# A change to a kernel

A Trainium2 kernel in Tile for eight cores. Each change is traced through the code before it is run; then its result is given, and at the end why.

## The inputs

From the reference program:

~~~python
D_MODEL = 1024
BATCH = 1
SEQ = 1024
DEPTH = 1
SSM_GROUP = 16
SSM_WIDTH = D_MODEL // 2
SSM_GROUPS = SSM_WIDTH // SSM_GROUP
SSM_STATE = 64
CONV_WIDTH = D_MODEL
CONV_K = 3
D_FF = 4 * D_MODEL
NORM_EPS = 1e-6
DT_MIN = 1e-3
DT_MAX = 1e-1
SPLIT_SIZES = (SSM_WIDTH, CONV_WIDTH, CONV_WIDTH, CONV_WIDTH, D_MODEL, D_MODEL)
IN_COLS = sum(SPLIT_SIZES)
SPLIT_POINTS = tuple(int(v) for v in np.cumsum(SPLIT_SIZES)[:-1])
kernel_name = "hybrid_s5_shortconv_gated_block"
~~~

The reference program's inputs, by name, type and shape, before any split over the cores:

~~~text
x: bfloat16 [1, 1024, 1024]
norm_mix_g: bfloat16 [1, 1024]
w_in: bfloat16 [1, 1024, 5632]
b_in: bfloat16 [1, 5632]
lam_re: bfloat16 [1, 32, 64]
lam_im: bfloat16 [1, 32, 64]
log_dt: bfloat16 [1, 32]
ssm_b_re: bfloat16 [1, 32, 64, 16]
ssm_b_im: bfloat16 [1, 32, 64, 16]
ssm_c_re: bfloat16 [1, 32, 16, 64]
ssm_c_im: bfloat16 [1, 32, 16, 64]
ssm_d: bfloat16 [1, 512]
w_glu_a: bfloat16 [1, 512, 1024]
w_glu_b: bfloat16 [1, 512, 1024]
conv_w: bfloat16 [1, 3, 1024]
conv_b: bfloat16 [1, 1024]
w_conv_out: bfloat16 [1, 1024, 1024]
w_out: bfloat16 [1, 1024, 1024]
norm_mlp_g: bfloat16 [1, 1024]
w_ff1: bfloat16 [1, 1024, 4096]
w_ff2: bfloat16 [1, 4096, 1024]
norm_final_g: bfloat16 [1024]
~~~

## The kernel

This version passes the check below. Parts that the changes do not touch are left out, as marked.

~~~python
import contextlib
import concourse.bass as bass
import concourse.tile as tile
from concourse import mybir
from concourse.libnrt import (
    PhysicalAddress,
    get_dma_mask_from_physical,
    logical_to_physical_core_id,
)
from concourse.masks import make_identity
BF = mybir.dt.bfloat16
F32 = mybir.dt.float32
AF = mybir.ActivationFunctionType
OP = mybir.AluOpType
POOL = mybir.EngineType.Pool
ORDERED = {mybir.EngineType.PE, mybir.EngineType.Activation, mybir.EngineType.DVE, POOL}
EPS = 1e-6
MAGIC = 12582912.0
TWO_PI = 6.283185307179586
KEEP = {
    "x_own", "cols", "g_fin", "w_ga", "w_gb", "w_co", "w_o", "w_f1", "x_tl", "pairs", "z_mine", "z_all",
    "c_mine", "c_all", "g_mine", "g_all", "xg", "ident", "sqrt_eps", "colt",
}
def input_shard_spec():
    every = ("core_a", "core_b", "hbm")
    return {
# ... lines 27 to 38 left out
    }
def _peer(arm, rank):
    lg = arm.logical - arm.logical % 8 + rank
    phys = logical_to_physical_core_id(lg, arm.node_id_4, trn_type="TRN2")
    pa = PhysicalAddress.from_phys(phys)
    return pa, get_dma_mask_from_physical(arm.pa.phys, phys)
def kernel(tc: tile.TileContext, ins: dict, outs: list) -> None:
    nc = tc.nc
    out = outs[0]
    v, s, g, te, sy = nc.vector, nc.scalar, nc.gpsimd, nc.tensor, nc.sync
    pid = sy.partition_id()
    with (
        tc.tile_pool(name="sb", bufs=1) as sb,
        tc.tile_pool(name="ps", bufs=1, space=bass.MemoryType.PSUM) as pp,
        contextlib.ExitStack() as early_stack,
    ):
        early = early_stack.enter_context(tc.tile_pool(name="early", bufs=1))
        def T(name, shape, dt=BF):
            return (sb if name in KEEP else early).tile(shape, dt, name=name)
        def PS(tag, shape, dt, bufs):
            return pp.tile(shape, dt, name=tag, tag=tag, bufs=bufs)
        fl = lambda t: t[:].rearrange("p a b c -> p (a b c)")
        f3 = lambda t: t.rearrange("p a b -> p (a b)")
        small = lambda name: T(name, [128, 4], F32)
        x_nat = T("x_nat", [128, 8, 1024])
        w_in = T("w_in", [128, 8, 704])
        rows = T("rows", [16, 128])
        rowt = T("rowt", [21, 128])
        ldt = T("ldt", [128, 4])
        cnat = T("cnat", [64, 2, 2, 64])
        ynat = T("ynat", [128, 2, 4, 16])
        b_u = T("b_u", [1, 64])
        x_own = T("x_own", [128, 1, 1024])
        x_tl = T("x_tl", [128, 4, 256])
        g_fin = T("g_fin", [128, 256])
        w_ga = T("w_ga", [128, 4, 1024])
# ... lines 75 to 77 left out
        w_f1 = T("w_f1", [128, 8, 2048])
# ... lines 79 to 82 left out
        g_mine = T("g_mine", [128, 2, 8, 128])
        g_all = T("g_all", [128, 8, 2, 128])
        cols = T("cols", [128, 16], F32)
        colt = T("colt", [128, 21], F32)
        g_mix = lambda k: cols[:, k : k + 1]
        lam_re, lam_im = cols[:, 8:12], cols[:, 12:16]
        tcol = lambda i: colt[:, i : i + 1]
        xT = T("xT", [128, 8, 8, 128])
        sq = T("sq", [128, 1024])
# ... lines 92 to 94 left out
        warm = T("warm", [128, 512])
        ident = T("ident", [128, 128])
        pw_exp = T("pw_exp", [128, 4], F32)
        preload = T("preload", [128, 1], F32)
        ones = T("ones", [1, 128])
        pairs = T("pairs", [128, 128], F32)
        sqrt_eps = T("sqrt_eps", [128, 1], F32)
        V0, V1, V2, V3, V4, V5, V6, V7, NK = 0, 9, 18, 26, 34, 42, 50, 51, 52
        kv = T("kv", [128, NK], F32)
        ph = T("ph", [128, NK], F32)
        cidx = T("cidx", [128, 128], F32)
        ph2 = T("ph2", [128, 2], F32)
# ... lines 107 to 109 left out
        skip = T("skip", [128, 4, 128])
        W2PI = 6.28317
        xsrc = ins["x"][0].rearrange("(c t) d -> c t d", t=8)
        wsrc = ins["w_in"][0].rearrange("(k p) f -> p k f", p=128)
        def load_x(e, t, n=1):
            e.dma_start(out=x_nat[:, t : t + n, :], in_=xsrc[:, t : t + n, :])
        def load_rows(e, dst, src):
            e.dma_start(out=dst, in_=src)
        for i, nm in enumerate(("lam_re", "lam_im")):
            s.dma_start(
                out=rows[8 + 4 * i : 12 + 4 * i, :].rearrange("g (h n) -> g h n", h=2),
                in_=ins[nm][0].unsqueeze(1).to_broadcast([4, 2, 64]),
            )
        load_x(s, 1)
        load_x(sy, 0)
        sy.dma_start(out=ldt[:], in_=ins["log_dt"][0].partition_broadcast(128))
        sy.dma_start(out=rows[0:8, :], in_=ins["norm_mix_g"][0].rearrange("(k p) -> k p", p=128))
        load_x(sy, 2, 2)
        load_x(sy, 4, 2)
        load_x(sy, 6, 2)
        sy.dma_start(out=w_in[:, :, 448:704], in_=wsrc[:, :, bass.ds(pid * 256 + 3584, 256)])
        for i, bn in enumerate(("ssm_b_re", "ssm_b_im")):
            for h in range(2):
                sy.dma_start(out=ynat[64 * h : 64 * h + 64, i, :, :], in_=ins[bn][0].rearrange("g n c -> n g c"))
        for i, cn in enumerate(("ssm_c_re", "ssm_c_im")):
            sy.dma_start(
                out=cnat[:, i, :, :],
                in_=ins[cn][0].rearrange("g c n -> (g c) n").unsqueeze(1).to_broadcast([64, 2, 64]),
            )
        sy.dma_start(out=w_in[:, :, 0:64], in_=wsrc[:, :, bass.ds(pid * 64, 64)])
        sy.dma_start(out=b_u[:], in_=ins["b_in"][0:1, bass.ds(pid * 64, 64)])
        sy.dma_start(
            out=rowt[11:13, :],
            in_=ins["b_in"][0, 3584:5632].rearrange("(r i p) -> i r p", i=2, p=128)[:, bass.ds(pid, 1), :],
        )
# ... lines 145 to 152 left out
        sy.dma_start(out=rowt[0:8, :], in_=ins["norm_mlp_g"][0].rearrange("(k p) -> k p", p=128))
        sy.dma_start(out=rowt[13:16, :], in_=ins["conv_w"][0])
        sy.dma_start(out=rowt[16:17, :], in_=ins["conv_b"][:, :])
        for i, base in ((1, 1536), (2, 2560), (0, 512)):
# ... lines 157 to 160 left out
        sy.dma_start(out=x_own[:], in_=xsrc[:, bass.ds(pid, 1), :])
        for dst, name in ((w_gb, "w_glu_b"), (w_ga, "w_glu_a")):
# ... lines 163 to 172 left out
        for dst, name, n in ((w_co, "w_conv_out", 8), (w_o, "w_out", 8)):
            src = ins[name][0].rearrange("(k p) d -> p k d", p=128)
            for k in range(n):
                sy.dma_start(out=dst[:, k, :], in_=src[:, k, :])
        src = ins["w_ff1"][0].rearrange("(k p) f -> p k f", p=128)
        for q in range(2):
            for k in range(8):
                sy.dma_start(out=w_f1[:, k, 1024 * q : 1024 * q + 1024], in_=src[:, k, 1024 * q : 1024 * q + 1024])
        def square_act(t):
            s.activation(sq[:], x_nat[:, t, :], AF.Square, accum_out=ssq[:, t : t + 1])
        def square_dve(t):
            v.scalar_tensor_tensor(out=sq2[:], in0=x_nat[:, t, :], scalar=1.0, in1=x_nat[:, t, :], op0=OP.mult, op1=OP.mult, accum_out=ssq[:, t : t + 1])
        def invert(t):
            a = slice(t, t + 2)
            v.tensor_scalar(out=rstd[:, a], in0=ssq[:, a], scalar1=1.0 / 1024, scalar2=EPS, op0=OP.mult, op1=OP.add)
            g.tensor_tensor(out=rstd[:, a], in0=rstd[:, a], in1=pw_exp[:, 0:2], op=OP.pow)
        def scale(t):
            v.tensor_scalar(out=x_nat[:, t, :], in0=x_nat[:, t, :], scalar1=rstd[:, t : t + 1], scalar2=None, op0=OP.mult)
        def flip(half, k, on_act):
            t0 = 4 * half
            pt = PS("tp", [128, 4, 128], BF, 3)
            for j in range(4):
                te.transpose(pt[:, j, :], x_nat[:, t0 + j, 128 * k : 128 * k + 128], ident[:])
            if on_act:
                s.activation(xT[:, k, t0 : t0 + 4, :], pt[:], AF.Copy, scale=g_mix(k))
            else:
                v.tensor_scalar(out=xT[:, k, t0 : t0 + 4, :], in0=pt[:], scalar1=g_mix(k), scalar2=None, op0=OP.mult)
        def project(half, col):
            ps = PS("mm", [128, 512], F32, 5)
            for k in range(8):
                te.matmul(ps[:], w_in[:, k, col : col + 128], xT[:, k, 4 * half : 4 * half + 4, :], start=k == 0, stop=k == 7)
            return ps
        p4 = lambda ps: ps[:].rearrange("p (t c) -> p t c", t=4)
        def gate(ps, half, i):
            s.activation(g_mine[:, i, 4 * half : 4 * half + 4, :], p4(ps), AF.Sigmoid, bias=tcol(11 + i))
        cg = T("cg", [128, 8, 128])
        cb_ = T("cbg", [128, 8, 128])
        halves = [slice(0, 4), slice(4, 8)]
        def conv_gate(half):
            ps = project(half, 64 + 128)
            s.activation(cg[:, halves[half], :], p4(ps), AF.Identity, bias=tcol(9))
        def conv_value(half):
            ps = project(half, 64 + 256)
            v.scalar_tensor_tensor(out=vbuf[:, 2 + 4 * half : 6 + 4 * half, :], in0=p4(ps), scalar=tcol(10), in1=cg[:, halves[half], :], op0=OP.add, op1=OP.mult)
        def conv_out_gate(half):
            ps = project(half, 64)
            s.activation(cb_[:, halves[half], :], p4(ps), AF.Identity, bias=tcol(8))
        dt_t, lrdt, theta, turns = small("dt_t"), small("lrdt"), small("theta"), small("turns")
        f1, f8, f8r, rho = small("f1"), small("f8"), small("f8r"), small("rho")
        den, dn2 = small("den"), small("dn2")
        cyc = T("cyc", [128, 4, NK], F32)
        cyr = T("cyr", [128, 4, NK], F32)
        ex = T("ex", [128, 4, NK], F32)
        pwr = T("pwr", [128, 4, NK], F32)
        base = T("base", [128, 4, 128], F32)
        rot = T("rot", [128, 2, 4, 128], F32)
# ... lines 229 to 233 left out
        er = T("er", [128, 4, 2], F32)
        q = T("q", [128, 4, 2], F32)
        q2 = T("q2", [128, 4, 2], F32)
        bb = T("bb", [128, 2, 4, 16], F32)
        bt = T("bt", [128, 2, 4, 16], F32)
        C1, C2 = 6.28125, 0.0019350051879882812
        C3 = TWO_PI - C1 - C2
        pair_of = lambda t: t.unsqueeze(2).to_broadcast([128, 4, 2])
        per_col = lambda t: t[:].unsqueeze(2).to_broadcast([128, 4, NK])
        per_group = lambda t: t[:].unsqueeze(1).to_broadcast([128, 4, NK])
        def ts(o, i, a, op0, b=None, op1=None):
            if op1 is None:
                v.tensor_scalar(out=o, in0=i, scalar1=a, scalar2=None, op0=op0)
            else:
                v.tensor_scalar(out=o, in0=i, scalar1=a, scalar2=b, op0=op0, op1=op1)
        def reduce_angle(c):
            v.scalar_tensor_tensor(out=theta[:], in0=turns[:], scalar=-c, in1=theta[:], op0=OP.mult, op1=OP.add)
        def rot_fraction(i):
            v.scalar_tensor_tensor(out=rot[:, i], in0=rot[:, i], scalar=-MAGIC, in1=base[:], op0=OP.add, op1=OP.subtract)
        def rot_sine(i):
            s.activation(rot[:, i], rot[:, i], AF.Sin, scale=-W2PI, bias=rb[:, i : i + 1])
        def cmul(e, out_t, n, x1, x2, v1, v2, tag):
            t1 = early.tile([128, 4, n, 16], F32, name=tag + "1", tag=tag + "1", bufs=1)
            t2 = early.tile([128, 4, n, 16], F32, name=tag + "2", tag=tag + "2", bufs=1)
            for tt, xx, vi in ((t1, x1, v1), (t2, x2, v2)):
                a = xx.unsqueeze(2).to_broadcast([128, 4, n, 16])
                b = pwr[:, :, vi : vi + n].unsqueeze(3).to_broadcast([128, 4, n, 16])
                e.tensor_tensor(out=tt[:], in0=a, in1=b, op=OP.mult)
            e.tensor_tensor(out=fl(out_t), in0=fl(t1), in1=fl(t2), op=OP.add)
        def warm_up(n):
            for _ in range(n):
                te.matmul(psw_[:], warm[:, 0:128], warm[:], start=True, stop=True)
# ... lines 266 to 269 left out
        ) as cc, tc.manual_schedule(engines=ORDERED):
# ... lines 271 to 288 left out
            ts(rb[:], ph2[:], W2PI, OP.mult)
            v.memset(zwin[:], 0.0)
            v.memset(vbuf[:, 0:2, 0:1], 0.0)
            v.memset(ones[:], 1.0)
            v.memset(sqrt_eps[:], EPS)
            psw_ = PS("mm", [128, 512], F32, 5)
            warm_up(8)
            s.activation(preload[:], pw_exp[:, 0:1], AF.Exp)
# ... lines 297 to 299 left out
            for n in range(1, 4):
                v.tensor_copy(pairs[:, 32 * n : 32 * n + 32], pairs[:, 0:32])
            square_act(0)
            s.activation(dt_t[:], ldt[:], AF.Exp)
            square_dve(1)
            invert(0)
            psr = PS("tp", [128, 16], BF, 3)
            te.transpose(psr[:], rows[:], ident[0:16, 0:16])
            v.tensor_copy(cols[:], psr[:])
            warm_up(9)
            v.tensor_tensor(out=theta[:], in0=lam_im, in1=dt_t[:], op=OP.mult)
            v.tensor_tensor(out=lrdt[:], in0=lam_re, in1=dt_t[:], op=OP.mult)
            ts(turns[:], theta[:], 1.0 / TWO_PI, OP.mult, MAGIC, OP.add)
            square_act(2)
            square_dve(3)
            invert(2)
            scale(0)
            ts(turns[:], turns[:], -MAGIC, OP.add)
            scale(1)
            reduce_angle(C1)
            square_act(4)
            scale(2)
            reduce_angle(C2)
            scale(3)
            reduce_angle(C3)
            square_act(5)
            flip(0, 0, False)
            ts(f1[:], theta[:], 1.0 / TWO_PI, OP.mult, -0.5, OP.max)
            flip(0, 1, True)
            flip(0, 2, False)
            ts(f1[:], f1[:], 0.5, OP.min, 8.0, OP.mult)
            invert(4)
            flip(0, 3, True)
            flip(0, 4, False)
            ts(f8r[:], f1[:], MAGIC, OP.add)
            flip(0, 5, False)
            ts(f8r[:], f8r[:], -MAGIC, OP.add)
            flip(0, 6, True)
            flip(0, 7, False)
            v.tensor_sub(f8[:], f1[:], f8r[:])
            ts(f1[:], f1[:], 0.125, OP.mult)
            pga = [project(0, 448), project(0, 576)]
            g.tensor_tensor(
                out=base[:],
                in0=f8[:].unsqueeze(2).to_broadcast([128, 4, 128]),
                in1=cidx[:].unsqueeze(1).to_broadcast([128, 4, 128]),
                op=OP.mult,
            )
            scale(4)
            scale(5)
            square_act(6)
            square_dve(7)
            invert(6)
            g.tensor_scalar(out=rot[:, 0], in0=base[:], scalar1=ph2[:, 0:1], scalar2=MAGIC, op0=OP.add, op1=OP.add)
            v.tensor_tensor(out=ex[:], in0=per_col(lrdt), in1=per_group(kv), op=OP.mult)
            v.tensor_tensor(out=cyc[:], in0=per_col(f1), in1=per_group(kv), op=OP.mult)
            s.activation(rho[:], lrdt[:], AF.Exp, scale=8.0)
            s.activation(ex[:], ex[:], AF.Exp)
            scale(6)
            v.tensor_tensor(out=cyc[:], in0=cyc[:], in1=per_group(ph), op=OP.add)
            scale(7)
            ts(cyr[:], cyc[:], MAGIC, OP.add)
            v.scalar_tensor_tensor(out=cyc[:], in0=cyr[:], scalar=-MAGIC, in1=cyc[:], op0=OP.add, op1=OP.subtract)
            s.activation(cyc[:], cyc[:], AF.Sin, scale=-6.2831845)
            g.tensor_scalar(out=rot[:, 1], in0=base[:], scalar1=ph2[:, 1:2], scalar2=MAGIC, op0=OP.add, op1=OP.add)
            v.tensor_tensor(out=den[:], in0=lam_re, in1=lam_re, op=OP.mult)
            v.tensor_tensor(out=dn2[:], in0=lam_im, in1=lam_im, op=OP.mult)
            flip(1, 0, False)
            v.tensor_tensor(out=den[:], in0=den[:], in1=dn2[:], op=OP.add)
            flip(1, 1, True)
            v.tensor_tensor(out=pwr[:], in0=cyc[:], in1=ex[:], op=OP.mult)
            flip(1, 2, False)
            v.reciprocal(den[:], den[:])
            ts(pwr[:, :, V6 : V6 + 1], pwr[:, :, V6 : V6 + 1], -1.0, OP.add)
            flip(1, 3, True)
            flip(1, 4, False)
            v.tensor_tensor(out=er[:], in0=pwr[:, :, V6 : V6 + 2], in1=pair_of(den[:]), op=OP.mult)
            flip(1, 5, True)
            flip(1, 6, False)
            v.tensor_tensor(out=q[:], in0=er[:], in1=pair_of(lam_re), op=OP.mult)
            v.tensor_tensor(out=q2[:], in0=er[:], in1=pair_of(lam_im), op=OP.mult)
            flip(1, 7, True)
            for i in range(2):
                pc = PS("tp", [128, 64], BF, 3)
                te.transpose(pc[:], cnat[:, i].rearrange("p h n -> p (h n)"), ident[0:64, 0:64])
                s.activation(xc[:, i].rearrange("p g c -> p (g c)"), pc[:], AF.Copy)
            pst = PS("tp", [128, 21], BF, 3)
            te.transpose(pst[:], rowt[:], ident[0:21, 0:21])
            v.tensor_copy(colt[:], pst[:])
            cmul(g, ca, 9, xc[:, 0], xc[:, 1], V0, V1, "ca")
            v.tensor_tensor(out=q[:, :, 0], in0=q[:, :, 0], in1=q2[:, :, 1], op=OP.add)
            v.tensor_tensor(out=q[:, :, 1], in0=q[:, :, 1], in1=q2[:, :, 0], op=OP.subtract)
            rot_fraction(0)
            rot_sine(0)
            qb = lambda i: q[:, :, i].unsqueeze(1).unsqueeze(3).to_broadcast([128, 2, 4, 16])
            v.tensor_tensor(out=bb[:], in0=ynat[:], in1=qb(0), op=OP.mult)
            v.tensor_tensor(out=bt[:], in0=ynat[:], in1=qb(1), op=OP.mult)
            v.tensor_tensor(out=bb[:, 0], in0=bb[:, 0], in1=bt[:, 1], op=OP.subtract)
            v.tensor_tensor(out=bb[:, 1], in0=bb[:, 1], in1=bt[:, 0], op=OP.add)
            g.tensor_copy(zwin[0:64, :, 112:128], bb[0:64, 0])
            g.tensor_copy(zwin[64:128, :, 112:128], bb[64:128, 1])
            for gi in range(4):
                g.tensor_scalar(out=skip[:, gi, :], in0=ident[:], scalar1=tcol(17 + gi), scalar2=None, op0=OP.mult)
            rot_fraction(1)
            rot_sine(1)
            cmul(v, wn, 8, bb[:, 0], bb[:, 1], V4, V5, "wn")
            psu = PS("mm", [128, 8, 64], F32, 5)
            for t in range(8):
                te.matmul(psu[:, t, :], ones[:], b_u[:], start=True, stop=False)
                for k in range(8):
                    te.matmul(psu[:, t, :], xT[:, k, t, :], w_in[:, k, 0:64], start=False, stop=k == 7)
            u_nat = T("u_nat", [128, 4, 8, 16])
            s.activation(u_nat[:], psu[:].rearrange("p t (g a) -> p g t a", g=4), AF.Copy)
            gate(pga[0], 0, 0)
            gate(pga[1], 0, 1)
            conv_gate(0)
            ptu = PS("tp", [128, 4, 128], BF, 3)
            for gi in range(4):
                te.transpose(ptu[:, gi, :], u_nat[:, gi].rearrange("p t a -> p (t a)"), ident[:])
            uT = T("uT", [128, 4, 128])
            v.tensor_copy(uT[:], ptu[:])
            conv_value(0)
            wT = T("wT", [128, 4, 128])
            wTs = T("wTs", [128, 4, 128])
            ptw = PS("tp", [128, 4, 128], BF, 3)
# ... lines 425 to 453 left out
            st = T("st", [128, 4, 128], F32)
            v.tensor_tensor(out=f3(v1[:]), in0=f3(psw[:]), in1=f3(rot[:, 0]), op=OP.mult)
            v.tensor_tensor(out=f3(v2[:]), in0=f3(psx[:]), in1=f3(rot[:, 1]), op=OP.mult)
            conv_out_gate(0)
            v.tensor_tensor(out=f3(v1[:]), in0=f3(v1[:]), in1=f3(v2[:]), op=OP.add)
            v.tensor_tensor_scan(out=f3(st[:]), data0=f3(decay[:]), data1=f3(v1[:]), initial=0.0, op0=OP.mult, op1=OP.add)
            p1 = T("p1", [128, 4, 128])
            p2 = T("p2", [128, 4, 128])
            v.tensor_tensor(out=f3(p1[:]), in0=f3(st[:]), in1=f3(rot[:, 0]), op=OP.mult)
            v.tensor_tensor(out=f3(p2[:]), in0=f3(st[:]), in1=f3(rot[:, 1]), op=OP.mult)
            conv_gate(1)
            psy = PS("mm", [128, 4, 128], F32, 5)
            for gi in range(4):
                te.matmul(psy[:, gi, :], dl[:, gi, :], uT[:, gi, :], start=True, stop=False)
                te.matmul(psy[:, gi, 1:128], ca[:, gi, 1:9, :].rearrange("p k a -> p (k a)"), p1[:, gi, 0:127], start=False, stop=False)
                te.matmul(psy[:, gi, 1:128], cas[:, gi].rearrange("p k a -> p (k a)"), p2[:, gi, 0:127], start=False, stop=True)
            s.activation(f3(z_mine[:]), f3(psy[:]), AF.Gelu_apprx_tanh)
            inc = cc.remote_dma_broadcast_einops(z_all[:], z_mine[:], remote_sem=s_z, rearrange="R (S a) g c -> S (R a) g c")
            cc.wait_inc(s_z, inc, acquire=[z_all[:]])
            conv_value(1)
            v.tensor_copy(vbuf[:, 0:2, 1:128], vbuf[:, 8:10, 0:127])
            o1 = T("o1", [128, 8, 128], F32)
            o2 = T("o2", [128, 8, 128], F32)
# ... lines 477 to 480 left out
            v.tensor_tensor(out=c_mine[:], in0=o1[:], in1=cb_[:], op=OP.mult)
            inc = cc.remote_dma_broadcast_einops(c_all[:], c_mine[:], remote_sem=s_c, rearrange="R p S c -> S p R c")
            cc.wait_inc(s_c, inc, acquire=[c_all[:]])
            xg = T("xg", [128, 8, 128])
            for b in range(2):
                pt = PS("tp", [128, 4, 128], BF, 3)
                for j in range(4):
                    k = 4 * b + j
# ... lines 489 to 493 left out
            gate(pgb[0], 1, 0)
            gate(pgb[1], 1, 1)
            inc = cc.remote_dma_broadcast_einops(g_all[:], g_mine[:], remote_sem=s_g, rearrange="R p i S c -> S p R i c")
            cc.wait_inc(s_g, inc, acquire=[g_all[:]])
        early_stack.close()
        early = early_stack.enter_context(tc.tile_pool(name="late", bufs=1, reuse_waits="tile"))
        w_f2 = T("w_f2", [128, 16, 1024])
        src = ins["w_ff2"][0].rearrange("(k p) d -> p k d", p=128)
# ... lines 502 to 507 left out
        part_p = T("part_p", [128, 4, 256])
# ... lines 509 to 513 left out
            sems=7,
        ) as cc:
            s_h, s_p, s_f = cc.sems[0], cc.sems[1:3], cc.sems[3:7]
            m_t = T("m_t", [128, 8, 128])
            ya = T("ya", [128, 8, 128], F32)
            gall = g_all[:].rearrange("p r i c -> p (r i) c")
            for b in range(2):
# ... lines 521 to 533 left out
            for b in range(2):
# ... lines 535 to 540 left out
                yb = early.tile([128, 4, 128], F32, name="yb", tag="yb", bufs=1)
# ... lines 542 to 561 left out
            h = T("h", [128, 4, 256], F32)
            sq = T("sqh", [128, 256])
            pth = PS("tp", [128, 4, 2, 128], BF, 3)
            for b in range(4):
                for j in range(2):
                    for n in range(4):
                        te.transpose(pth[32 * n : 32 * n + 32, b, j, :], mo[:, 2 * n + j, 32 * b : 32 * b + 32], ident[:], tile_position=(0, 32 * n))
            for b in range(2):
                a = slice(2 * b, 2 * b + 2)
                v.tensor_tensor(out=f3(h[:, a]), in0=pth[:, a].rearrange("p a b c -> p (a b c)"), in1=f3(x_tl[:, a]), op=OP.add)
            ssq_h = T("ssq_h", [128, 4], F32)
            inv_h = T("inv_h", [128, 4], F32)
            for b in range(4):
                s.activation(sq[:], h[:, b], AF.Square, accum_out=ssq_h[:, b : b + 1])
            psh = PS("tp", [128, 4], F32, 3)
            te.matmul(psh[:], pairs[:], ssq_h[:], start=True, stop=True)
            v.tensor_scalar(out=inv_h[:], in0=psh[:], scalar1=1.0 / 1024, scalar2=EPS, op0=OP.mult, op1=OP.add)
            v.reciprocal(inv_h[:], inv_h[:])
            f_own = T("f_own", [128, 16, 128])
            f_par = T("f_par", [128, 16, 128])
            for src_t, dst_t, nm in ((hg, f_own, "a"), (hg_p, f_par, "b")):
                for b in range(4):
# ... lines 584 to 590 left out
                    r = early.tile([128, 4, 128], BF, name="relu", tag="relu", bufs=2)
                    s.activation(r[:], psf[:], AF.Relu)
                    v.tensor_tensor(out=dst_t[:, a, :], in0=r[:], in1=r[:], op=OP.mult)
            def ff2(f_t, b):
                ps = PS("mm", [128, 256], F32, 5)
                for k in range(16):
                    for n in range(4):
                        te.matmul(
                            ps[32 * n : 32 * n + 32, :],
                            f_t[:, k, 32 * b : 32 * b + 32],
                            w_f2[:, k, 256 * n : 256 * n + 256],
                            start=k == 0,
                            stop=k == 15,
                            tile_position=(0, 32 * n),
                        )
                return ps
            for b in range(4):
                ps = ff2(f_par, b)
                s.activation(part[:, b, :], ps[:], AF.Copy)
                if b % 2 == 1:
                    a = slice(b - 1, b + 1)
                    for arm in tc.SwitchCoreId([POOL], n=256):
                        pa, mask = _peer(arm, (arm.logical % 8) ^ 1)
                        cc.remote_dma(part_p[:, a], part[:, a], remote_sem=s_p[b // 2], pid=pa.pnc, routing_id=pa.rid, dma_engine_mask=mask)
                        cc.wait_inc(s_p[b // 2], mask.bit_count(), acquire=[part_p[:, a]])
            ssf = T("ssf", [128, 4], F32)
            rf = T("rf", [128, 4], F32)
            for b in range(4):
                ps = ff2(f_own, b)
                c = slice(b, b + 1)
                v.scalar_tensor_tensor(out=h[:, b], in0=part_p[:, b], scalar=inv_h[:, c], in1=h[:, b], op0=OP.mult, op1=OP.add)
                v.scalar_tensor_tensor(out=h[:, b], in0=ps[:], scalar=inv_h[:, c], in1=h[:, b], op0=OP.mult, op1=OP.add)
                s.activation(sq[:], h[:, b], AF.Square, accum_out=ssf[:, c])
                psn = PS("tp", [128, 1], F32, 3)
                te.matmul(psn[:], pairs[:], ssf[:, c], start=True, stop=True)
                s.activation(rf[:, c], psn[:], AF.Sqrt, scale=1.0 / 1024, bias=sqrt_eps[:])
                v.reciprocal(rf[:, c], rf[:, c])
                v.scalar_tensor_tensor(out=o_fin[:, b], in0=h[:, b], scalar=rf[:, c], in1=g_fin[:], op0=OP.mult, op1=OP.mult)
                for arm in tc.SwitchCoreId([POOL], n=256):
# ... lines 630 to 636 left out
                    else:
                        pa, mask = _peer(arm, 0)
                        cc.remote_dma(rank0[:, b, me - 1, :], o_fin[:, b, :], remote_sem=s_f[b], pid=pa.pnc, routing_id=pa.rid, dma_engine_mask=mask)
        osrc = out[0].rearrange("(b q r) (n d) -> b n q r d", b=4, q=32, n=4)
        with tc.If(pid == 0):
            for b in range(4):
                for n in range(4):
# ... lines 644 to 649 left out
~~~

## The check

Each version is built for the chip and then run in the instruction-level simulator with its race detector on. The run must end, and the outputs must be finite and agree with the reference within bounds. A version can fail by a data race, a semaphore race, a deadlock, NaN or inf, wrong values, a read of memory that it has not written, or a refusal by the build. The simulator fills memory that was never written with NaN and refuses most reads of bytes that still belong to an earlier tile. Tile gives a tile its slot at its first write; tiles of one tag take their slots in the order in which the code first writes them, while other ready work may be reordered; a deadlock over slots is found when the kernel is built.

## Change 1, to the kernel above

~~~diff
--- before.py
+++ after.py
@@ -63,11 +63,10 @@
         x_nat = T("x_nat", [128, 8, 1024])
         w_in = T("w_in", [128, 8, 704])
         rows = T("rows", [16, 128])
-        rowt = T("rowt", [21, 128])
+        rowt = T("rowt", [22, 128])
         ldt = T("ldt", [128, 4])
         cnat = T("cnat", [64, 2, 2, 64])
         ynat = T("ynat", [128, 2, 4, 16])
-        b_u = T("b_u", [1, 64])
         x_own = T("x_own", [128, 1, 1024])
         x_tl = T("x_tl", [128, 4, 256])
         g_fin = T("g_fin", [128, 256])
@@ -83,7 +82,7 @@
         g_mine = T("g_mine", [128, 2, 8, 128])
         g_all = T("g_all", [128, 8, 2, 128])
         cols = T("cols", [128, 16], F32)
-        colt = T("colt", [128, 21], F32)
+        colt = T("colt", [128, 22], F32)
         g_mix = lambda k: cols[:, k : k + 1]
         lam_re, lam_im = cols[:, 8:12], cols[:, 12:16]
         tcol = lambda i: colt[:, i : i + 1]
@@ -96,7 +95,6 @@
         ident = T("ident", [128, 128])
         pw_exp = T("pw_exp", [128, 4], F32)
         preload = T("preload", [128, 1], F32)
-        ones = T("ones", [1, 128])
         pairs = T("pairs", [128, 128], F32)
         sqrt_eps = T("sqrt_eps", [128, 1], F32)
         V0, V1, V2, V3, V4, V5, V6, V7, NK = 0, 9, 18, 26, 34, 42, 50, 51, 52
@@ -113,18 +111,19 @@
         wsrc = ins["w_in"][0].rearrange("(k p) f -> p k f", p=128)
         def load_x(e, t, n=1):
             e.dma_start(out=x_nat[:, t : t + n, :], in_=xsrc[:, t : t + n, :])
-        def load_rows(e, dst, src):
-            e.dma_start(out=dst, in_=src)
-        for i, nm in enumerate(("lam_re", "lam_im")):
-            s.dma_start(
+        def load_lam(e, i, nm):
+            e.dma_start(
                 out=rows[8 + 4 * i : 12 + 4 * i, :].rearrange("g (h n) -> g h n", h=2),
                 in_=ins[nm][0].unsqueeze(1).to_broadcast([4, 2, 64]),
             )
-        load_x(s, 1)
+        load_lam(s, 1, "lam_im")
+        s.dma_start(out=rows[0:8, :], in_=ins["norm_mix_g"][0].rearrange("(k p) -> k p", p=128))
         load_x(sy, 0)
+        load_lam(sy, 0, "lam_re")
+        load_x(sy, 1)
+        load_x(sy, 2)
         sy.dma_start(out=ldt[:], in_=ins["log_dt"][0].partition_broadcast(128))
-        sy.dma_start(out=rows[0:8, :], in_=ins["norm_mix_g"][0].rearrange("(k p) -> k p", p=128))
-        load_x(sy, 2, 2)
+        load_x(sy, 3)
         load_x(sy, 4, 2)
         load_x(sy, 6, 2)
         sy.dma_start(out=w_in[:, :, 448:704], in_=wsrc[:, :, bass.ds(pid * 256 + 3584, 256)])
@@ -137,7 +136,10 @@
                 in_=ins[cn][0].rearrange("g c n -> (g c) n").unsqueeze(1).to_broadcast([64, 2, 64]),
             )
         sy.dma_start(out=w_in[:, :, 0:64], in_=wsrc[:, :, bass.ds(pid * 64, 64)])
-        sy.dma_start(out=b_u[:], in_=ins["b_in"][0:1, bass.ds(pid * 64, 64)])
+        sy.dma_start(
+            out=rowt[21:22, :].rearrange("o (h n) -> o h n", h=2),
+            in_=ins["b_in"][0:1, bass.ds(pid * 64, 64)].unsqueeze(1).to_broadcast([1, 2, 64]),
+        )
         sy.dma_start(
             out=rowt[11:13, :],
             in_=ins["b_in"][0, 3584:5632].rearrange("(r i p) -> i r p", i=2, p=128)[:, bass.ds(pid, 1), :],
@@ -174,10 +176,14 @@
             src = ins[name][0].rearrange("(k p) d -> p k d", p=128)
             for k in range(n):
                 sy.dma_start(out=dst[:, k, :], in_=src[:, k, :])
-        src = ins["w_ff1"][0].rearrange("(k p) f -> p k f", p=128)
-        for q in range(2):
-            for k in range(8):
-                sy.dma_start(out=w_f1[:, k, 1024 * q : 1024 * q + 1024], in_=src[:, k, 1024 * q : 1024 * q + 1024])
+        f1src = ins["w_ff1"][0].rearrange("(k p) f -> p k f", p=128)
+        def load_f1(n, gate):
+            for i in range(n[0], n[1]):
+                h, k = divmod(i, 8)
+                a = slice(1024 * h, 1024 * h + 1024)
+                if gate:
+                    g.memset(w_f1[0:1, k, a.start : a.start + 1], 0.0)
+                sy.dma_start(out=w_f1[:, k, a], in_=f1src[:, k, a])
         def square_act(t):
             s.activation(sq[:], x_nat[:, t, :], AF.Square, accum_out=ssq[:, t : t + 1])
         def square_dve(t):
@@ -289,7 +295,6 @@
             ts(rb[:], ph2[:], W2PI, OP.mult)
             v.memset(zwin[:], 0.0)
             v.memset(vbuf[:, 0:2, 0:1], 0.0)
-            v.memset(ones[:], 1.0)
             v.memset(sqrt_eps[:], EPS)
             psw_ = PS("mm", [128, 512], F32, 5)
             warm_up(8)
@@ -300,42 +305,43 @@
             for n in range(1, 4):
                 v.tensor_copy(pairs[:, 32 * n : 32 * n + 32], pairs[:, 0:32])
             square_act(0)
-            s.activation(dt_t[:], ldt[:], AF.Exp)
             square_dve(1)
             invert(0)
             psr = PS("tp", [128, 16], BF, 3)
             te.transpose(psr[:], rows[:], ident[0:16, 0:16])
             v.tensor_copy(cols[:], psr[:])
-            warm_up(9)
+            warm_up(8)
+            square_act(2)
+            s.activation(dt_t[:], ldt[:], AF.Exp)
+            square_dve(3)
+            invert(2)
             v.tensor_tensor(out=theta[:], in0=lam_im, in1=dt_t[:], op=OP.mult)
+            scale(0)
             v.tensor_tensor(out=lrdt[:], in0=lam_re, in1=dt_t[:], op=OP.mult)
             ts(turns[:], theta[:], 1.0 / TWO_PI, OP.mult, MAGIC, OP.add)
-            square_act(2)
-            square_dve(3)
-            invert(2)
-            scale(0)
+            scale(1)
             ts(turns[:], turns[:], -MAGIC, OP.add)
-            scale(1)
-            reduce_angle(C1)
             square_act(4)
             scale(2)
+            reduce_angle(C1)
+            scale(3)
             reduce_angle(C2)
-            scale(3)
-            reduce_angle(C3)
             square_act(5)
             flip(0, 0, False)
-            ts(f1[:], theta[:], 1.0 / TWO_PI, OP.mult, -0.5, OP.max)
+            reduce_angle(C3)
             flip(0, 1, True)
             flip(0, 2, False)
-            ts(f1[:], f1[:], 0.5, OP.min, 8.0, OP.mult)
+            ts(f1[:], theta[:], 1.0 / TWO_PI, OP.mult, -0.5, OP.max)
             invert(4)
             flip(0, 3, True)
             flip(0, 4, False)
+            ts(f1[:], f1[:], 0.5, OP.min, 8.0, OP.mult)
+            flip(0, 5, False)
             ts(f8r[:], f1[:], MAGIC, OP.add)
-            flip(0, 5, False)
-            ts(f8r[:], f8r[:], -MAGIC, OP.add)
             flip(0, 6, True)
             flip(0, 7, False)
+            ts(f8r[:], f8r[:], -MAGIC, OP.add)
+            scale(4)
             v.tensor_sub(f8[:], f1[:], f8r[:])
             ts(f1[:], f1[:], 0.125, OP.mult)
             pga = [project(0, 448), project(0, 576)]
@@ -345,52 +351,57 @@
                 in1=cidx[:].unsqueeze(1).to_broadcast([128, 4, 128]),
                 op=OP.mult,
             )
-            scale(4)
             scale(5)
             square_act(6)
-            square_dve(7)
-            invert(6)
-            g.tensor_scalar(out=rot[:, 0], in0=base[:], scalar1=ph2[:, 0:1], scalar2=MAGIC, op0=OP.add, op1=OP.add)
+            square_act(7)
+            v.tensor_tensor(out=cyc[:], in0=per_col(f1), in1=per_group(kv), op=OP.mult)
             v.tensor_tensor(out=ex[:], in0=per_col(lrdt), in1=per_group(kv), op=OP.mult)
-            v.tensor_tensor(out=cyc[:], in0=per_col(f1), in1=per_group(kv), op=OP.mult)
+            v.tensor_tensor(out=cyc[:], in0=cyc[:], in1=per_group(ph), op=OP.add)
             s.activation(rho[:], lrdt[:], AF.Exp, scale=8.0)
             s.activation(ex[:], ex[:], AF.Exp)
-            scale(6)
-            v.tensor_tensor(out=cyc[:], in0=cyc[:], in1=per_group(ph), op=OP.add)
-            scale(7)
+            v.tensor_tensor(out=den[:], in0=lam_re, in1=lam_re, op=OP.mult)
+            v.tensor_tensor(out=dn2[:], in0=lam_im, in1=lam_im, op=OP.mult)
             ts(cyr[:], cyc[:], MAGIC, OP.add)
+            v.tensor_tensor(out=den[:], in0=den[:], in1=dn2[:], op=OP.add)
             v.scalar_tensor_tensor(out=cyc[:], in0=cyr[:], scalar=-MAGIC, in1=cyc[:], op0=OP.add, op1=OP.subtract)
             s.activation(cyc[:], cyc[:], AF.Sin, scale=-6.2831845)
-            g.tensor_scalar(out=rot[:, 1], in0=base[:], scalar1=ph2[:, 1:2], scalar2=MAGIC, op0=OP.add, op1=OP.add)
-            v.tensor_tensor(out=den[:], in0=lam_re, in1=lam_re, op=OP.mult)
-            v.tensor_tensor(out=dn2[:], in0=lam_im, in1=lam_im, op=OP.mult)
-            flip(1, 0, False)
-            v.tensor_tensor(out=den[:], in0=den[:], in1=dn2[:], op=OP.add)
-            flip(1, 1, True)
-            v.tensor_tensor(out=pwr[:], in0=cyc[:], in1=ex[:], op=OP.mult)
-            flip(1, 2, False)
             v.reciprocal(den[:], den[:])
-            ts(pwr[:, :, V6 : V6 + 1], pwr[:, :, V6 : V6 + 1], -1.0, OP.add)
-            flip(1, 3, True)
-            flip(1, 4, False)
-            v.tensor_tensor(out=er[:], in0=pwr[:, :, V6 : V6 + 2], in1=pair_of(den[:]), op=OP.mult)
-            flip(1, 5, True)
-            flip(1, 6, False)
-            v.tensor_tensor(out=q[:], in0=er[:], in1=pair_of(lam_re), op=OP.mult)
-            v.tensor_tensor(out=q2[:], in0=er[:], in1=pair_of(lam_im), op=OP.mult)
-            flip(1, 7, True)
+            invert(6)
             for i in range(2):
                 pc = PS("tp", [128, 64], BF, 3)
                 te.transpose(pc[:], cnat[:, i].rearrange("p h n -> p (h n)"), ident[0:64, 0:64])
                 s.activation(xc[:, i].rearrange("p g c -> p (g c)"), pc[:], AF.Copy)
-            pst = PS("tp", [128, 21], BF, 3)
-            te.transpose(pst[:], rowt[:], ident[0:21, 0:21])
+            for i in range(2):
+                ts(rot[:, i], base[:], ph2[:, i : i + 1], OP.add, MAGIC, OP.add)
+            scale(6)
+            scale(7)
+            pst = PS("tp", [128, 22], BF, 3)
+            te.transpose(pst[:], rowt[:], ident[0:22, 0:22])
             v.tensor_copy(colt[:], pst[:])
+            pcg = PS("mm", [128, 512], F32, 5)
+            def flip_and_gate(k, on_act):
+                flip(1, k, on_act)
+                te.matmul(pcg[:], w_in[:, k, 192:320], xT[:, k, 0:4, :], start=k == 0, stop=k == 7)
+            flip_and_gate(0, False)
+            v.tensor_tensor(out=pwr[:], in0=cyc[:], in1=ex[:], op=OP.mult)
+            flip_and_gate(1, True)
+            flip_and_gate(2, False)
+            ts(pwr[:, :, V6 : V6 + 1], pwr[:, :, V6 : V6 + 1], -1.0, OP.add)
             cmul(g, ca, 9, xc[:, 0], xc[:, 1], V0, V1, "ca")
+            flip_and_gate(3, True)
+            flip_and_gate(4, False)
+            v.tensor_tensor(out=er[:], in0=pwr[:, :, V6 : V6 + 2], in1=pair_of(den[:]), op=OP.mult)
+            flip_and_gate(5, True)
+            flip_and_gate(6, False)
+            v.tensor_tensor(out=q[:], in0=er[:], in1=pair_of(lam_re), op=OP.mult)
+            v.tensor_tensor(out=q2[:], in0=er[:], in1=pair_of(lam_im), op=OP.mult)
+            flip_and_gate(7, True)
+            rot_fraction(0)
+            rot_sine(0)
             v.tensor_tensor(out=q[:, :, 0], in0=q[:, :, 0], in1=q2[:, :, 1], op=OP.add)
             v.tensor_tensor(out=q[:, :, 1], in0=q[:, :, 1], in1=q2[:, :, 0], op=OP.subtract)
-            rot_fraction(0)
-            rot_sine(0)
+            rot_fraction(1)
+            rot_sine(1)
             qb = lambda i: q[:, :, i].unsqueeze(1).unsqueeze(3).to_broadcast([128, 2, 4, 16])
             v.tensor_tensor(out=bb[:], in0=ynat[:], in1=qb(0), op=OP.mult)
             v.tensor_tensor(out=bt[:], in0=ynat[:], in1=qb(1), op=OP.mult)
@@ -398,27 +409,42 @@
             v.tensor_tensor(out=bb[:, 1], in0=bb[:, 1], in1=bt[:, 0], op=OP.add)
             g.tensor_copy(zwin[0:64, :, 112:128], bb[0:64, 0])
             g.tensor_copy(zwin[64:128, :, 112:128], bb[64:128, 1])
-            for gi in range(4):
-                g.tensor_scalar(out=skip[:, gi, :], in0=ident[:], scalar1=tcol(17 + gi), scalar2=None, op0=OP.mult)
-            rot_fraction(1)
-            rot_sine(1)
             cmul(v, wn, 8, bb[:, 0], bb[:, 1], V4, V5, "wn")
-            psu = PS("mm", [128, 8, 64], F32, 5)
-            for t in range(8):
-                te.matmul(psu[:, t, :], ones[:], b_u[:], start=True, stop=False)
-                for k in range(8):
-                    te.matmul(psu[:, t, :], xT[:, k, t, :], w_in[:, k, 0:64], start=False, stop=k == 7)
-            u_nat = T("u_nat", [128, 4, 8, 16])
-            s.activation(u_nat[:], psu[:].rearrange("p t (g a) -> p g t a", g=4), AF.Copy)
+            for gi in range(4):
+                ts(skip[:, gi, :], ident[:], tcol(17 + gi), OP.mult)
+            psu = PS("mm", [128, 512], F32, 5)
+            for k in range(8):
+                for h in range(2):
+                    te.matmul(
+                        psu[64 * h : 64 * h + 64, :],
+                        w_in[:, k, 0:64],
+                        xT[:, k, 4 * h : 4 * h + 4, :],
+                        start=k == 0,
+                        stop=k == 7,
+                        tile_position=(0, 64 * h),
+                    )
+            s.activation(cg[:, halves[0], :], p4(pcg), AF.Identity, bias=tcol(9))
+            u_ct = early.tile([128, 4, 128], BF, name="u_ct", tag="u_p1", bufs=1)
+            s.activation(u_ct[:], p4(psu), AF.Identity, bias=tcol(21))
             gate(pga[0], 0, 0)
             gate(pga[1], 0, 1)
-            conv_gate(0)
+            conv_value(0)
+            pt1 = PS("tp", [128, 8, 64], BF, 3)
+            for t in range(8):
+                a = slice(64 * (t // 4), 64 * (t // 4) + 64)
+                te.transpose(pt1[:, t, :], u_ct[a, t % 4, :], ident[a, a])
+            u_nat = T("u_nat", [128, 4, 8, 16])
+            v.tensor_copy(u_nat[:], pt1[:].rearrange("p t (g a) -> p g t a", g=4))
+            pcb = PS("mm", [128, 512], F32, 5)
+            def out_gate(k0, k1):
+                for k in range(k0, k1):
+                    te.matmul(pcb[:], w_in[:, k, 64:192], xT[:, k, 0:4, :], start=k == 0, stop=k == 7)
+            out_gate(0, 4)
             ptu = PS("tp", [128, 4, 128], BF, 3)
             for gi in range(4):
                 te.transpose(ptu[:, gi, :], u_nat[:, gi].rearrange("p t a -> p (t a)"), ident[:])
             uT = T("uT", [128, 4, 128])
             v.tensor_copy(uT[:], ptu[:])
-            conv_value(0)
             wT = T("wT", [128, 4, 128])
             wTs = T("wTs", [128, 4, 128])
             ptw = PS("tp", [128, 4, 128], BF, 3)
@@ -454,14 +480,16 @@
             st = T("st", [128, 4, 128], F32)
             v.tensor_tensor(out=f3(v1[:]), in0=f3(psw[:]), in1=f3(rot[:, 0]), op=OP.mult)
             v.tensor_tensor(out=f3(v2[:]), in0=f3(psx[:]), in1=f3(rot[:, 1]), op=OP.mult)
-            conv_out_gate(0)
+            out_gate(4, 8)
+            s.activation(cb_[:, halves[0], :], p4(pcb), AF.Identity, bias=tcol(8))
             v.tensor_tensor(out=f3(v1[:]), in0=f3(v1[:]), in1=f3(v2[:]), op=OP.add)
             v.tensor_tensor_scan(out=f3(st[:]), data0=f3(decay[:]), data1=f3(v1[:]), initial=0.0, op0=OP.mult, op1=OP.add)
-            p1 = T("p1", [128, 4, 128])
+            p1 = early.tile([128, 4, 128], BF, name="p1", tag="u_p1", bufs=1)
             p2 = T("p2", [128, 4, 128])
             v.tensor_tensor(out=f3(p1[:]), in0=f3(st[:]), in1=f3(rot[:, 0]), op=OP.mult)
             v.tensor_tensor(out=f3(p2[:]), in0=f3(st[:]), in1=f3(rot[:, 1]), op=OP.mult)
             conv_gate(1)
+            conv_value(1)
             psy = PS("mm", [128, 4, 128], F32, 5)
             for gi in range(4):
                 te.matmul(psy[:, gi, :], dl[:, gi, :], uT[:, gi, :], start=True, stop=False)
@@ -470,7 +498,7 @@
             s.activation(f3(z_mine[:]), f3(psy[:]), AF.Gelu_apprx_tanh)
             inc = cc.remote_dma_broadcast_einops(z_all[:], z_mine[:], remote_sem=s_z, rearrange="R (S a) g c -> S (R a) g c")
             cc.wait_inc(s_z, inc, acquire=[z_all[:]])
-            conv_value(1)
+            load_f1((0, 4), True)
             v.tensor_copy(vbuf[:, 0:2, 1:128], vbuf[:, 8:10, 0:127])
             o1 = T("o1", [128, 8, 128], F32)
             o2 = T("o2", [128, 8, 128], F32)
@@ -481,6 +509,7 @@
             v.tensor_tensor(out=c_mine[:], in0=o1[:], in1=cb_[:], op=OP.mult)
             inc = cc.remote_dma_broadcast_einops(c_all[:], c_mine[:], remote_sem=s_c, rearrange="R p S c -> S p R c")
             cc.wait_inc(s_c, inc, acquire=[c_all[:]])
+            load_f1((4, 8), True)
             xg = T("xg", [128, 8, 128])
             for b in range(2):
                 pt = PS("tp", [128, 4, 128], BF, 3)
@@ -494,6 +523,7 @@
             gate(pgb[0], 1, 0)
             gate(pgb[1], 1, 1)
             inc = cc.remote_dma_broadcast_einops(g_all[:], g_mine[:], remote_sem=s_g, rearrange="R p i S c -> S p R i c")
+            load_f1((8, 16), True)
             cc.wait_inc(s_g, inc, acquire=[g_all[:]])
         early_stack.close()
         early = early_stack.enter_context(tc.tile_pool(name="late", bufs=1, reuse_waits="tile"))
@@ -514,6 +544,8 @@
             sems=7,
         ) as cc:
             s_h, s_p, s_f = cc.sems[0], cc.sems[1:3], cc.sems[3:7]
+            stack = contextlib.ExitStack()
+            stack.enter_context(tc.manual_schedule(engines=ORDERED - {POOL}))
             m_t = T("m_t", [128, 8, 128])
             ya = T("ya", [128, 8, 128], F32)
             gall = g_all[:].rearrange("p r i c -> p (r i) c")
@@ -562,21 +594,23 @@
             h = T("h", [128, 4, 256], F32)
             sq = T("sqh", [128, 256])
             pth = PS("tp", [128, 4, 2, 128], BF, 3)
-            for b in range(4):
-                for j in range(2):
-                    for n in range(4):
-                        te.transpose(pth[32 * n : 32 * n + 32, b, j, :], mo[:, 2 * n + j, 32 * b : 32 * b + 32], ident[:], tile_position=(0, 32 * n))
-            for b in range(2):
-                a = slice(2 * b, 2 * b + 2)
-                v.tensor_tensor(out=f3(h[:, a]), in0=pth[:, a].rearrange("p a b c -> p (a b c)"), in1=f3(x_tl[:, a]), op=OP.add)
             ssq_h = T("ssq_h", [128, 4], F32)
             inv_h = T("inv_h", [128, 4], F32)
-            for b in range(4):
-                s.activation(sq[:], h[:, b], AF.Square, accum_out=ssq_h[:, b : b + 1])
-            psh = PS("tp", [128, 4], F32, 3)
-            te.matmul(psh[:], pairs[:], ssq_h[:], start=True, stop=True)
-            v.tensor_scalar(out=inv_h[:], in0=psh[:], scalar1=1.0 / 1024, scalar2=EPS, op0=OP.mult, op1=OP.add)
-            v.reciprocal(inv_h[:], inv_h[:])
+            def residual():
+                for b in range(4):
+                    for j in range(2):
+                        for n in range(4):
+                            te.transpose(pth[32 * n : 32 * n + 32, b, j, :], mo[:, 2 * n + j, 32 * b : 32 * b + 32], ident[:], tile_position=(0, 32 * n))
+                for b in range(2):
+                    a = slice(2 * b, 2 * b + 2)
+                    v.tensor_tensor(out=f3(h[:, a]), in0=pth[:, a].rearrange("p a b c -> p (a b c)"), in1=f3(x_tl[:, a]), op=OP.add)
+                for b in range(4):
+                    s.activation(sq[:], h[:, b], AF.Square, accum_out=ssq_h[:, b : b + 1])
+            def residual_scale():
+                psh = PS("tp", [128, 4], F32, 3)
+                te.matmul(psh[:], pairs[:], ssq_h[:], start=True, stop=True)
+                v.tensor_scalar(out=inv_h[:], in0=psh[:], scalar1=1.0 / 1024, scalar2=EPS, op0=OP.mult, op1=OP.add)
+                v.reciprocal(inv_h[:], inv_h[:])
             f_own = T("f_own", [128, 16, 128])
             f_par = T("f_par", [128, 16, 128])
             for src_t, dst_t, nm in ((hg, f_own, "a"), (hg_p, f_par, "b")):
@@ -591,9 +625,15 @@
                     r = early.tile([128, 4, 128], BF, name="relu", tag="relu", bufs=2)
                     s.activation(r[:], psf[:], AF.Relu)
                     v.tensor_tensor(out=dst_t[:, a, :], in0=r[:], in1=r[:], op=OP.mult)
-            def ff2(f_t, b):
+                    if nm == "a" and b == 0:
+                        residual()
+                    if nm == "a" and b == 1:
+                        residual_scale()
+            def ff2(f_t, b, hook=None):
                 ps = PS("mm", [128, 256], F32, 5)
                 for k in range(16):
+                    if hook and k == 11:
+                        hook()
                     for n in range(4):
                         te.matmul(
                             ps[32 * n : 32 * n + 32, :],
@@ -615,12 +655,13 @@
                         cc.wait_inc(s_p[b // 2], mask.bit_count(), acquire=[part_p[:, a]])
             ssf = T("ssf", [128, 4], F32)
             rf = T("rf", [128, 4], F32)
-            for b in range(4):
-                ps = ff2(f_own, b)
+            def add_partner(b):
+                v.scalar_tensor_tensor(out=h[:, b], in0=part_p[:, b], scalar=inv_h[:, b : b + 1], in1=h[:, b], op0=OP.mult, op1=OP.add)
+            def add_own(b, ps):
+                v.scalar_tensor_tensor(out=h[:, b], in0=ps[:], scalar=inv_h[:, b : b + 1], in1=h[:, b], op0=OP.mult, op1=OP.add)
+                s.activation(sq[:], h[:, b], AF.Square, accum_out=ssf[:, b : b + 1])
+            def finish(b):
                 c = slice(b, b + 1)
-                v.scalar_tensor_tensor(out=h[:, b], in0=part_p[:, b], scalar=inv_h[:, c], in1=h[:, b], op0=OP.mult, op1=OP.add)
-                v.scalar_tensor_tensor(out=h[:, b], in0=ps[:], scalar=inv_h[:, c], in1=h[:, b], op0=OP.mult, op1=OP.add)
-                s.activation(sq[:], h[:, b], AF.Square, accum_out=ssf[:, c])
                 psn = PS("tp", [128, 1], F32, 3)
                 te.matmul(psn[:], pairs[:], ssf[:, c], start=True, stop=True)
                 s.activation(rf[:, c], psn[:], AF.Sqrt, scale=1.0 / 1024, bias=sqrt_eps[:])
@@ -637,6 +678,15 @@
                     else:
                         pa, mask = _peer(arm, 0)
                         cc.remote_dma(rank0[:, b, me - 1, :], o_fin[:, b, :], remote_sem=s_f[b], pid=pa.pnc, routing_id=pa.rid, dma_engine_mask=mask)
+            add_partner(0)
+            add_partner(1)
+            add_own(0, ff2(f_own, 0))
+            add_partner(2)
+            add_partner(3)
+            for b in range(1, 4):
+                add_own(b, ff2(f_own, b, lambda: finish(b - 1)))
+            finish(3)
+            stack.close()
         osrc = out[0].rearrange("(b q r) (n d) -> b n q r d", b=4, q=32, n=4)
         with tc.If(pid == 0):
             for b in range(4):
~~~

### Trace

1. The hunks in order:
 - `rowt` grows to [22,128] and `colt` to [128,22]. `b_u` and `ones` go.
 - Loads are reordered. `rows` is filled through `load_lam`, and `rowt[21:22]` receives the u bias twice.
 - The `w_f1` loads become `load_f1`, gated by a Pool memset of one element.
 - Squares, scales and angle operations are reordered, and `rot` moves from Pool to VectorE.
 - `pcg` (tag `mm`) accumulates between the flips of half 1.
 - `psu` becomes channel-major in two column tiles. New are `u_ct` (tag `u_p1`, shared with `p1`), `pt1` (tag `tp`) and `pcb` (tag `mm`), the last split in two parts.
 - The late part enters `manual_schedule` without POOL. The residual is deferred into the FF1 loop, and `finish` is hooked into `ff2`.

2. Input loads. `load_lam(s, 1, "lam_im")` writes rows 12:16, `load_lam(sy, 0, "lam_re")` writes 8:12, and the norm weight writes 0:8. All 16 rows are written before `te.transpose(psr[:], rows[:], ...)`. The `x_nat` slots loaded are 0, 1, 2, 3, 4:6 and 6:8, which is all eight. For `rowt`, row 21 receives [1,2,64] from a 64-column slice repeated twice, 128 elements in all. The transpose gives column 21, so `tcol(21)` on partition p is bias p mod 64. `pst` is [128,22] in BF, 44 bytes in one bank.

3. `load_f1`. The calls are (0,4), (4,8) and (8,16). For i=0, h=0 and k=0; for i=7, k=7; for i=8, h=1 and k=0; for i=15, h=1 and k=7. All 16 blocks are loaded once. The memset writes `w_f1[0:1, k, a.start : a.start + 1]`, inside the bytes that the following DMA rewrites. Could the zero land last? Both accesses touch one tile, and Tile's write-after-write edge puts the DMA after the memset. `w_f1` is in `KEEP`, so closing `early_stack` does not free it. Could Pool wait for an SP load that waits for Pool? The memset takes no input from a load, and no Pool instruction ahead of it reads `w_f1`, so no cycle appears.

4. Early scalar chain. `dt_t` is written before `theta` and `lrdt`. `invert(2)` reads sums 2 (ScalarE) and 3 (VectorE). `invert(4)` follows `square_act(4)` and `square_act(5)`. `invert(6)` follows `square_act(6)` and `square_act(7)`. `scale(4)` stands after `invert(4)`, and `scale(6)` after `invert(6)`. On Pool the order is power for 4, `base`, power for 6, `cmul`. VectorE waits for `base` at `ts(rot[:, i], base[:], ...)`, while Pool's `base` needs `f8`, issued earlier on VectorE. No engine waits for a later instruction of its own. `rot_fraction(i)` comes after both `rot` writes.

5. `pcg` and slots of `mm`. The first writes run `psw_`, `pga[0]`, `pga[1]`, `pcg`, `psu`: five slots. The sixth, in `conv_value(0)`, needs one of the five released; the last printed use of `psw_` is `warm_up(8)`. `pcg` reads `xT[:, k, 0:4, :]`, half 0, filled by `flip(0, k)`; its start is at k=0 and stop at k=7. The transposes between go to `tp` banks, so no other start clears its bits. `cg` is written from it before `conv_value(0)` reads `cg`. Slots close.

6. `psu`. For k=0, h=0: output partitions 0:64, stationary `w_in[:, 0, 0:64]`, 512 moving columns, position (0,0). For h=1: partitions 64:128, position (0,64). Does the second start erase the first? The Trainium skill's PSUM page limits a start to the bank and the 32-partition quadrants written: 0-1 for h=0 and 2-3 for h=1. They are disjoint. The page also allows different column tiles in one bank. One row of 512 fp32 is 2048 bytes, exactly a bank. This place is sound.

7. `u_ct` is [128,4,128] BF. Partition 64h+c holds channel c of times 4h to 4h+3, and the bias column matches. It shares `u_p1`, one slot, with `p1`. Its readers are the eight transposes into `pt1`, on PE ahead of the `uT` path that produces `st` and therefore `p1`. The release does not depend on `p1`, so no slot cycle.

8. `pt1`. The lines are:
 `a = slice(64 * (t // 4), 64 * (t // 4) + 64)`
 `te.transpose(pt1[:, t, :], u_ct[a, t % 4, :], ident[a, a])`
 - t=0: input partitions 0:64, identity 0:64 square, output [128,64] at bytes 0:128 of the slot.
 - t=3: still partitions 0:64, bytes 384:512.
 - t=4: input and identity start at partition 64, output bytes 512:640.
 - t=7: partitions 64:128, bytes 896:1024.
 The values come out right: `pt1[c', t, ch]` is what the `u_nat` copy expects. Every identity block is a diagonal block, so it is an identity.

9. Which array tiles does step 8 use? The row tile follows from where the operands start in SBUF. K is 64, so t=0..3 use row tile 0 and t=4..7 row tile 64. All eight write all 128 partitions of `pt1`, 1024 bytes, inside one bank. Do t=3 and t=4 have an order? Both are on PE, so Tile gives queue order only. Instructions on disjoint row groups run concurrently on TensorE, starting a few ns apart. The PSUM page states that different row tiles may not access one bank at the same time, that software must keep them apart, and that such writes into one bank and quadrant raise the collision error. Disjoint columns do not help, since the rule is by bank and quadrant, and a transpose here writes 64 columns.

10. Does something else separate them? `manual_schedule` fixes order on PE, which is issue order. Nothing stands in the loop between t=3 and t=4, neither a full-array matmul nor another engine's result. The removed `psu` code mixed K=1 and K=128 in one bank, but a K=128 matmul spans every row group and cannot run beside the other. The printed `cnat` transposes start at partition 0 and have a tile per `i`. So step 9 is a new unordered pair in one bank.

11. `pcb`. `out_gate(0, 4)` starts at k=0 and `out_gate(4, 8)` stops at k=7. Between them only other `mm` and `tp` slots are written in the printed lines; lines 425 to 453 of the first listing are left out. `cb_` is written before `c_mine` reads it.

12. Late part. `residual()` runs after FF1 block 0 and `residual_scale()` after block 1, both before `add_partner(0)`, so `h` and `inv_h` exist. `pth` is [4,2,128] BF, 2048 bytes. Its transposes have K=128 and only column tiles, unlike `pt1`.

13. Hook. `lambda: finish(b - 1)` is called inside the same iteration: b=1 finishes 0, b=2 finishes 1, b=3 finishes 2, then `finish(3)`. `psn` lies in a `tp` bank, so the open `ps` group keeps its bits. For b=1 PE waits for ScalarE's square of block 0, which follows `add_own(0, ...)`. VectorE earlier waits for `part_p`, which the partner sends after its `f_par` products, all issued before. No cycle is printed. The body of the hidden late lines under program order is not visible.

14. Weighing. Loads, slots, accumulation groups, bias and tail order close on the printed lines. The one remaining fault is `pt1`: transposes at t=3 and t=4, from row tiles 0 and 64, write one bank and all quadrants with only queue order between them. The remaining doubt is whether the detector models row tiles of one engine. The forecast is a PSUM bank conflict, reported as a data race.

Verdict before the run: it fails with a data race (chance of passing: 35 in 100).

### Result

The version failed with a data race.

~~~text
concourse.bass_interp.WorkerRaceCondition: Worker process crashed during simulation: 1 (exit code 1), 2 (exit code 1), 3 (exit code 1), 4 (exit code 1), 5 (exit code 1), 6 (exit code 1), 7 (exit code 1), 8 (exit code 1)
Worker 1 raised bass_rust.PsumBankConflict: PSUM bank conflict (core 0): PE WRITE(tp_551) and the earlier PE WRITE(tp_551) both use PSUM bank 7, partitions 0-31, and nothing orders them: the earlier instruction is PE instruction #272 and engine PE is only synchronized with PE instructions through #248. PSUM collision: two Tensor Engine matmuls from different row tiles (stationary operands at SBUF partitions 0 and 64, tiling mode 64x128) write the same PSUM bank quadrant (partitions 0-127 and 0-127) without ordering. The PE array runs different row tiles of one tiling mode concurrently; on trn2 [cut]
Prior Instruction I-555 :  PE Matmult out=[dt.bfloat16@tp_551_set+192:[[512, 128], [1, 64]]] in=[dt.bfloat16@ident_134_set:[[128, 64], [1, 64]], dt.bfloat16@u_ct_537_set+384:[[512, 64], [1, 128]]] start_tensor_calc=True stop_tensor_calc=True is_transpose=True tile_size=(64, 128) tile_position=(0, 0) ldweights=False  layer=timed_kernel
Current Instruction I-556 :  PE Matmult out=[dt.bfloat16@tp_551_set+256:[[512, 128], [1, 64]]] in=[dt.bfloat16@ident_134_set+8256:[[128, 64], [1, 64]], dt.bfloat16@u_ct_537_set+32768:[[512, 64], [1, 128]]] start_tensor_calc=True stop_tensor_calc=True is_transpose=True tile_size=(64, 128) tile_position=(64, 0) ldweights=False  layer=timed_kernel
Prior Instruction Traceback:
File "kernel.py", line 435, in kernel
te.transpose(pt1[:, t, :], u_ct[a, t % 4, :], ident[a, a])
~~~

## Trying a fix

Step 9 found this fault. The prior instruction I-555 is t=3, row tile 0, offset 192; the current I-556 is t=4, row tile 64, offset 256; both write `tp_551` in bank 7. The message is cut after "on trn2". Each row tile needs its own PSUM tile.

~~~diff
--- before.py
+++ after.py
@@ -430,10 +430,11 @@
             gate(pga[1], 0, 1)
             conv_value(0)
-            pt1 = PS("tp", [128, 8, 64], BF, 3)
-            for t in range(8):
-                a = slice(64 * (t // 4), 64 * (t // 4) + 64)
-                te.transpose(pt1[:, t, :], u_ct[a, t % 4, :], ident[a, a])
             u_nat = T("u_nat", [128, 4, 8, 16])
-            v.tensor_copy(u_nat[:], pt1[:].rearrange("p t (g a) -> p g t a", g=4))
+            for h in range(2):
+                pt1 = PS("tp", [128, 4, 64], BF, 3)
+                a = slice(64 * h, 64 * h + 64)
+                for t in range(4):
+                    te.transpose(pt1[:, t, :], u_ct[a, t, :], ident[a, a])
+                v.tensor_copy(u_nat[:, :, 4 * h : 4 * h + 4, :], pt1[:].rearrange("p t (g a) -> p g t a", g=4))
             pcb = PS("mm", [128, 512], F32, 5)
             def out_gate(k0, k1):
~~~

The two row tiles now write different `tp` slots, and two live tiles never share a bank. The three slots suffice: both halves are copied on VectorE before `uT`, and `u_nat` receives times 0:4 and 4:8. The PSUM total stays at eight banks. The remaining risk is a fault after this point, above all in the newly ordered late part with its left-out lines, which the first run never reached. Chance of passing: 82 in 100.

The patched version passed the check.

The run confirms that with a tile for each row tile the check passes; the patched version was not run on a chip. The patch cures the fault: the two row tiles no longer share a bank, and the copy split by half still fills all of `u_nat`. It keeps the change and the row tiles' freedom to overlap. It gives up the single copy and takes one more `tp` tile. No other printed place shows the slip.

## Why change 1 failed

The Trainium skill's PSUM page gives the deciding rule: different row tiles may not access one bank at the same time, and software must order them. Before the change, `psu` was formed with the chunks already on the partitions and `t` and the channels along the columns, so `u_nat` needed no transposes from two partition halves.

A chip could be harmed too: for such TensorE writes into one bank and quadrant, the page reports error 1004 at 4 or more fp32 columns per matmul and silently wrong sums at 1 or 2. Those measurements are of fp32 columns, and the transposes here write bf16.

The trace in hindsight. The forecast was right, and step 9 decided it, with the byte offsets of step 8 behind it.

The result settles the doubt in step 14: the detector does model row tiles of one engine. Step 11 stopped at left-out lines between the two parts of `pcb`, and step 13 at hidden late lines; the patched version keeps both changes, so neither fails this check. The column-tiled `psu` of step 6 also stays in the patched version. No second fault showed.

To carry over. When a matmul or transpose is split by the SBUF start partition of its operands, check whether two different row tiles of one tiling mode write the same quadrant of one PSUM bank with only PE queue order between them; disjoint columns do not separate them.
